# A change to a kernel

A Trainium2 kernel in raw Bass. Each change is traced through the code before it is run; then its result is given, and at the end why.

## The inputs

From the reference program:

~~~python
D_MODEL = 1024
BATCH = 1
SEQ = 512
DEPTH = 2
DEC_BATCH = 8
DEC_SEQ = 4
PAST_LEN = 1024
PAGE_SIZE = 128
N_META = 16
N_MIXERS = 2
N_MLA_LAYERS = (DEPTH + 1) // 2
N_LRU_LAYERS = DEPTH // 2
N_HEADS = 16
Q_LORA = 384
KV_LORA = 256
QK_NOPE = 64
QK_ROPE = 32
V_HEAD = 64
ROPE_THETA = 10000.0
ATTN_SCALE = (QK_NOPE + QK_ROPE) ** -0.5
Q_BLOCK = 128
LRU_WIDTH = D_MODEL
LRU_BLOCKS = 8
LRU_BLOCK = LRU_WIDTH // LRU_BLOCKS
CONV_W = 4
LRU_C = 8.0
D_FF = ((8 * D_MODEL + 3 * 256 - 1) // (3 * 256)) * 256
ALPHA = (2 * DEPTH) ** 0.25
BETA = (8 * DEPTH) ** -0.25
NORM_EPS = 1e-5
kernel_name = 'hybrid_mla_rglru_decoder_step'
~~~

The reference program's inputs, by name, type and shape:

~~~text
x_prompt: float32 [1, 512, 1024]
x_sample: float32 [8, 4, 1024]
cache_latent: float32 [1, 80, 128, 256]
cache_krope: float32 [1, 80, 128, 32]
page_table: int32 [8, 8]
state_lru_h: float32 [1, 8, 1024]
state_conv: float32 [1, 8, 3, 1024]
meta_tokens: float32 [16, 1024]
mla_w_in: float32 [1, 1024, 672]
mla_q_norm: float32 [1, 384]
mla_w_q_up: float32 [1, 384, 1536]
mla_kv_norm: float32 [1, 256]
mla_w_uk: float32 [1, 256, 16, 64]
mla_w_uv: float32 [1, 256, 16, 64]
mla_w_o: float32 [1, 1024, 1024]
lru_w_in: float32 [1, 1024, 2048]
lru_conv_w: float32 [1, 4, 1024]
lru_conv_b: float32 [1, 1024]
lru_w_a: float32 [1, 8, 128, 128]
lru_b_a: float32 [1, 1024]
lru_w_i: float32 [1, 8, 128, 128]
lru_b_i: float32 [1, 1024]
lru_lambda: float32 [1, 1024]
lru_w_o: float32 [1, 1024, 1024]
ffn_w_gu: float32 [2, 1024, 5632]
ffn_w_down: float32 [2, 2816, 1024]
ln_g: float32 [2, 2, 1024]
ln_b: float32 [2, 2, 1024]
~~~

## The kernel

This version passes the check below. Parts that the changes do not touch are left out, as marked.

~~~python
from contextlib import ExitStack
import numpy as np
import concourse.bass as bass
from concourse import mybir
F32 = mybir.dt.float32
F32R = mybir.dt.float32r
BF16 = mybir.dt.bfloat16
I32 = mybir.dt.int32
ALU = mybir.AluOpType
ACT = mybir.ActivationFunctionType
AX = mybir.AxisListType
P = 128
D = 1024
KD = D // P
SEQ, META = 512, 16
NP = SEQ + META
B, TS = 8, 4
NS = B * TS
T = NP + NS
TH = T // 2
HEADS, NOPE, ROPE, VH = 16, 64, 32, 64
QL_R, KV_R = 384, 256
KQ, KC = QL_R // P, KV_R // P
PAST, PAGE = 1024, 128
PAGES = PAST // PAGE
ROWS = HEADS * TS
FF = 2816
FT = FF // P
FH = FT // 2
CONV = 4
ALPHA = (2 * 2) ** 0.25
SCALE = (NOPE + ROPE) ** -0.5
EPS = 1e-5
LRU_C = 8.0
NEG = -1.0e30
PR_AT = (0, 128, 384, 768, 1280, 1808)
XR = T // 5
UP = 3 + NP
UL = UP + B * (3 + TS)
V_G, V_B, V_CW = 0, 32, 64
V_CB, V_BA, V_BI, V_LAM, V_QN, V_KN = 96, 104, 112, 120, 128, 131
NV = 133
C_IN = 0
C_WO = 3
C_FF0 = 7
C_LRU = 37
C_LO = 45
C_FF1 = 49
C_END = 79
W_MAX = FH * 2 * P
W_D = KD * 2 * P
W_LRU = W_D + 2 * P
def chunk_cols(c):
    if C_LRU <= c < C_LO:
        return W_LRU
    for base in (C_FF0, C_FF1):
        if base <= c < base + 30 and (c - base) % 15 >= FH:
            return W_MAX
    return W_D
# ... lines 60 to 73 left out
def above_zero(v):
    return not isinstance(v, int) or v > 0
def trunk(nc, x_prompt, x_sample, cache_latent, cache_krope, page_table, state_lru_h, state_conv, meta_tokens,
# ... lines 77 to 81 left out
    N_POOL = cache_latent.shape[1]
    with ExitStack() as ctx:
        top = [(nc.sbuf_base + 63) // 64 * 64]
        def place(name, shape, dt, at):
            size = int(np.prod(shape[1:])) * (2 if dt == BF16 else 4)
            return nc.alloc_sbuf_tensor_at(name, shape, dt, offset=at), at + (size + 31) // 32 * 32
        def sb(name, shape, dt=F32):
            t, top[0] = place(name, shape, dt, top[0])
            return t
        def area(at, end):
            pos = [at]
            def put(name, shape, dt=F32):
                t, pos[0] = place(name, shape, dt, pos[0])
                assert pos[0] <= end, (name, pos[0], end)
                return t
            return put
# ... lines 98 to 101 left out
        ident = sb("ident", [P, P])
# ... lines 103 to 116 left out
        LIMIT = nc.sbuf_top
        put = area(reg, LIMIT)
# ... lines 119 to 122 left out
        wuv = put("wuv", [P, KC, HEADS * VH])
        wq = [put(f"wq{s}", [P, KQ, P]) for s in range(2)]
        wuk = put("wuk", [P, KC, P])
        K = [put(f"K{s}", [P, NP]) for s in range(2)]
        Q = [put(f"Q{s}", [P, T]) for s in range(2)]
        rt = put("rt", [32, 2, T])
        Vs = [put(f"Vs{s}", [P, 5, VH]) for s in range(2)]
        lat = [put(f"lat{s}", [P, KV_R + ROPE]) for s in range(2)]
        cnew = put("cnew", [NS, KV_R + ROPE])
        late_at = reg + 50000
        qlat = put("qlat", [P, KC, B, HEADS, TS])
        qrot = put("qrot", [P, B, HEADS, TS])
        wukT = put("wukT", [NOPE, KV_R])
        mx = put("mx", [P, 2])
        rsum = put("rsum", [P, 4])
        Ctok = [put(f"Ctok{s}", [P, PAGES, KV_R + ROPE]) for s in range(2)]
        put = area(LIMIT - 28672, LIMIT)
        xin = put("xin", [XR, 5, D])
        prow = put("prow", [P, 2, P])
        srow = put("srow", [32, D])
        cst = put("cst", [P, P + B * NS])
        spt = put("spt", [P, 6, KD])
        put = area(ring_at, ring_end)
        zsq = put("zsq", [P, KQ + KC, T])
        put = area(ring_at, ring_end)
        V = put("V", [P, 5, HEADS * VH])
        Pr = [put(f"Pr{s}", [P, PR_AT[5]]) for s in range(2)]
        PT = put("PT", [P, 4, NP])
        PT4 = put("PT4", [META, META])
        put = area(ring_at, ring_end)
        CT = put("CT", [P, KC, PAST])
        CTR = put("CTR", [P, PAST])
# ... lines 155 to 159 left out
        OL = put("OL", [P, KC, HEADS, B, TS])
        put = area(reg, LIMIT)
# ... lines 162 to 167 left out
        put = area(reg, LIMIT)
        yh = put("yh", [P, KD, T], F32R)
        yl = put("yl", [P, KD, T], F32R)
        U = [put(f"U{s}", [P, UL]) for s in range(2)]
# ... lines 172 to 184 left out
        put = area(LIMIT - 4160, LIMIT)
        hrow = put("hrow", [36, D])
        put = area(reg, LIMIT)
        yrow = [put(f"yrow{s}", [P, D]) for s in range(2)]
        ps = ctx.enter_context(nc.psum_tensor("ps", [P, 8 * 512], F32))
        def pair(j, lo=0, hi=P):
            return ps[lo:hi, 1024 * j:1024 * j + 1024].rearrange("p (h c) -> p h c", h=2)[:, :, 0:TH]
        def halves(ap):
            return ap.rearrange("p (h c) -> p h c", h=2)
        def samples_of(t):
            return t[:, UP:UL].rearrange("p (b s) -> p b s", b=B)[:, :, 0:TS]
        def sem(name):
            return ctx.enter_context(nc.semaphore(name))
# ... lines 198 to 210 left out
        s_v, s_ve, s_vd = sem("v_sum"), sem("v_act"), sem("v_dve")
        wq_in, wuk_in = [sem("wq_in0"), sem("wq_in1")], sem("wuk_in")
        wq_sw, v_cp, q_sum, q_act, q_dve, q_rot = (sem(n) for n in ("wq_sw", "v_cp", "q_sum", "q_act", "q_dve", "q_rot"))
        k_sum, k_act, k_dve = sem("k_sum"), sem("k_act"), sem("k_dve")
        wt_sum, wt_rd, ql_sum, ql_rd = (sem(n) for n in ("wt_sum", "wt_rd", "ql_sum", "ql_rd"))
        sc_sum, sc_max, sc_exp, sc_inv, sc_nrm, pt_sum, pt_rd = (sem(n) for n in (
            "sc_sum", "sc_max", "sc_exp", "sc_inv", "sc_nrm", "pt_sum", "pt_rd"))
        o_sum, o_hi, o_lo = sem("o_sum"), sem("o_hi"), sem("o_lo")
# ... lines 219 to 236 left out
        FFN = [(C_FF0, 0), (C_FF1, 1)]
        @block.sync
        def _(sp):
            def slot_free(c):
                if above_zero(c - 1):
                    sp.wait_ge(lo_ok, c - 1)
            def load(w, cols, c, u):
                slot_free(c)
                K_, W_ = w
                view = raw[u][:, 0:K_ * W_].rearrange("p (k n) -> p k n", k=K_)
                for k0, k1 in (w4 if K_ == KD else w4d):
                    sp.dma_start(view[:, k0:k1, :], cols(k0, k1)).then_inc(raw_in[u], 16)
# ... lines 249 to 253 left out
            sp.dma_start(xin[NP - 4 * XR:XR, 4, :], x_sample.rearrange("b t d -> (b t) d")).then_inc(in_x[4], 16)
            sp.dma_start(ident[:], c_ident).then_inc(in_id, 16)
            win = mla_w_in[0].rearrange("(k p) n -> p k n", p=P)
            for c in range(2):
# ... lines 258 to 268 left out
            sp.dma_start(cst[:, 0:P], c_mask).then_inc(in_cst, 16)
            sp.dma_start(cst[:, P:P + B * NS], c_smask).then_inc(in_cst, 16)
            sp.dma_start(trig[:], c_trig).then_inc(in_att, 16)
            sp.dma_start(wuv[:], mla_w_uv[0].rearrange("(k p) h v -> p k (h v)", p=P)).then_inc(in_att, 16)
# ... lines 273 to 275 left out
            for d0, s0, n in ((0, 512, 160), (160, 656, 16), (176, 640, 16), (192, 0, 64)):
                sp.dma_start(last[:, :, d0:d0 + n], win[:, :, s0:s0 + n]).then_inc(raw_in[0], 16)
            wo = mla_w_o[0].rearrange("(k p) n -> p k n", p=P)
            for j in range(2):
# ... lines 280 to 283 left out
            for u in range(2):
                sp.dma_start(wq[u][:, :, 0:hw], wqv[:, :, hw * u:hw * u + hw]).then_inc(wq_in[u], 16)
            sp.dma_start(wuk[:], wukv[:, :, 0:P]).then_inc(wuk_in, 16)
            def sample_pages(b, u):
                for n in range(PAGES):
                    page = sp.value_load(pages[0:1, bass.ds(b * PAGES + n, 1)], min_val=0, max_val=N_POOL - 1)
                    sp.dma_start(Ctok[u][:, n:n + 1, 0:KV_R],
                                 cache_latent[0, bass.ds(page, 1)].rearrange("a p c -> p a c")).then_inc(pg_in[u], 16)
                    sp.dma_start(Ctok[u][:, n:n + 1, KV_R:KV_R + ROPE],
                                 cache_krope[0, bass.ds(page, 1)].rearrange("a p c -> p a c")).then_inc(pg_in[u], 16)
            sp.wait_ge(s_xt, KD)
            sp.wait_ge(s_pt_, 2)
            sp.wait_ge(s_stt, 1)
            sp.wait_ge(s_cb, 3)
            sp.wait_ge(s_par, 26)
            sp.wait_ge(in_pg, 16)
            for u in range(2):
                sample_pages(u, u)
            with sp.Fori(0, HEADS // 2 - 1) as i:
                for u in range(2):
                    sp.wait_ge(q_sum, i * 2 + (u + 1))
                    sp.dma_start(wq[u][:, :, 0:hw], wqv[:, :, bass.ds(i * (2 * hw) + (u + 2) * hw, hw)]
                                 ).then_inc(wq_in[u], 16)
                sp.wait_ge(wt_sum, i * 2 + 2)
                sp.dma_start(wuk[:], wukv[:, :, bass.ds(i * P + P, P)]).then_inc(wuk_in, 16)
            with sp.Fori(0, B // 2 - 1) as i:
                for u in range(2):
                    sp.wait_ge(d_o, i * 2 + (u + 1))
                    sample_pages(i * 2 + (u + 2), u)
            for j in range(2, 4):
                load((KD, 256), lambda k0, k1: wo[:, k0:k1, 256 * j:256 * j + 256], C_WO + j, (C_WO + j) % 2)
            def load_gu(layer, half, c, j, q, u):
                gu = ffn_w_gu[layer].rearrange("(k p) n -> p k n", p=P)
                slot_free(c)
                view = raw[u][:, 0:W_D].rearrange("p (k n) -> p k n", k=KD)
                col = j * P + half * FH * P
                for k0, k1 in ((0, 4), (4, 8)):
                    sp.dma_start(view[:, k0:k1, 0:P], gu[:, k0:k1, bass.ds(col, P)]).then_inc(raw_in[u], 16)
                    sp.dma_start(view[:, k0:k1, P:2 * P], gu[:, k0:k1, bass.ds(col + FF, P)]).then_inc(raw_in[u], 16)
            def ffn(base, layer):
                for half in range(2):
                    b0 = base + 15 * half
                    chunk_loop(sp, b0, FH, lambda c, j, q, u: load_gu(layer, half, c, j, q, u))
                    dn = ffn_w_down[layer].rearrange("(k p) n -> p k n", p=P)[:, half * FH:(half + 1) * FH, :]
                    chunk_loop(sp, b0 + FH, 4, lambda c, j, q, u: load(
                        (FH, 256), lambda k0, k1: dn[:, k0:k1, bass.ds(j * 256, 256)], c, u), tail=0)
            ffn(*FFN[0])
            lin = lru_w_in[0].rearrange("(k p) n -> p k n", p=P)
            def load_lru(c, j, q, u):
                slot_free(c)
                view = raw[u][:, 0:W_D].rearrange("p (k n) -> p k n", k=KD)
                sp.dma_start(view[:, :, 0:P], lin[:, :, bass.ds(j * P, P)]).then_inc(raw_in[u], 16)
                sp.dma_start(view[:, :, P:2 * P], lin[:, :, bass.ds(j * P + D, P)]).then_inc(raw_in[u], 16)
                for n, w in enumerate((lru_w_a, lru_w_i)):
                    sp.dma_start(raw[u][:, W_D + n * P:W_D + n * P + P].rearrange("p (a n) -> p a n", a=1),
                                 w[0, bass.ds(j, 1)].rearrange("a k n -> k a n")).then_inc(raw_in[u], 16)
# ... lines 340 to 344 left out
            for t in range(5):
# ... lines 346 to 349 left out
                else:
                    sp.dma_start(y_sample.rearrange("b t d -> (b t) d"), yrow[0][0:NS, :]).then_inc(y_out[0], 16)
            sp.wait_ge(y_out[0], 48)
            sp.wait_ge(y_out[1], 32)
        @block.tensor
        def _(pe):
            def dense(jp, u, K_, W_, col, rh, rl, done, first=None):
                hi = wh[u][:, 0:K_ * W_].rearrange("p (k n) -> p k n", k=K_)
                lo = wl[u][:, 0:K_ * W_].rearrange("p (k n) -> p k n", k=K_)
                for k in range(K_):
                    if first is not None:
                        first(k)
                    for n, (w, x) in enumerate(((hi, rh), (hi, rl), (lo, rh))):
                        for h in range(2):
                            mm = pe.matmul(ps[:, 1024 * jp + 512 * h:1024 * jp + 512 * h + TH], w[:, k, col:col + P],
                                           x[:, k, h * TH:(h + 1) * TH], start=(k == 0 and n == 0),
                                           stop=(k == K_ - 1 and n == 2))
                mm.then_inc(done, 1)
            def chunk(c, u, K_, W_, rh, rl, first=None):
                pe.wait_ge(lo_ok, c + 1)
                if above_zero(c):
                    pe.wait_ge(f0_ok, c)
                dense(0, u, K_, W_, 0, rh, rl, t0_ok, first)
                if above_zero(c):
                    pe.wait_ge(f1_ok, c)
                dense(1, u, K_, W_, P, rh, rl, t1_ok)
# ... lines 376 to 386 left out
            pe.wait_ge(in_par, 144)
            pe.transpose(ps[:, 0:96], prow[0:96, 0, :], ident[0:96, 0:96]).then_inc(s_pt_, 1)
            pe.transpose(ps[:, 96:NV], prow[0:NV - 96, 1, :], ident[0:NV - 96, 0:NV - 96]).then_inc(s_pt_, 1)
            pe.wait_ge(s_xe, 6)
            pe.wait_ge(in_st, 32)
# ... lines 392 to 402 left out
            for jp, tiles, o in ((2, range(KQ), 1), (3, range(KQ, KQ + KC), 2)):
# ... lines 404 to 408 left out
                mm.then_inc(s_zms, 1)
            pe.wait_ge(s_z, KQ + KC)
            pe.wait_ge(s_kr, 4)
            for t in range(6):
# ... lines 413 to 418 left out
                pe.transpose(ps[0:n, bank + KV_R:bank + KV_R + ROPE], krs[64:96, t0:t0 + n],
                             ident[64:96, 64:96]).then_inc(s_lt, 1)
            pe.wait_ge(in_att, 32)
            g = 0
            for kt in range(5):
                n = P if kt < 4 else META
                for h in range(2):
                    if g >= 6:
                        pe.wait_ge(s_ve if g % 2 == 0 else s_vd, (g - 6) // 2 + 1)
                    bank = 512 * (2 + g % 6)
                    for k in range(KC):
                        mm = pe.matmul(ps[0:n, bank:bank + 512], z[:, KQ + k, kt * P:kt * P + n],
                                       wuv[:, k, h * 512:(h + 1) * 512], start=(k == 0), stop=(k == KC - 1))
                    mm.then_inc(s_v, 1)
                    g += 1
            def keys(p):
                pe.wait_ge(wuk_in, (p + 1) * 16)
                for h in range(2):
                    for k in range(KC):
                        mm = pe.matmul(ps[:, 512 * h:512 * h + NP // 2], wuk[:, k, :],
                                       z[:, KQ + k, h * (NP // 2):(h + 1) * (NP // 2)], start=(k == 0), stop=(k == KC - 1))
                mm.then_inc(k_sum, 1)
            def queries(h, u, n):
                if n == 0:
                    pe.wait_ge(wq_sw, h * 2 + 2)
                for k in range(KQ):
                    mm = pe.matmul(ps[:, 512 * n:512 * n + TH], wq[u][:, k, :], z[:, k, n * TH:(n + 1) * TH],
                                   start=(k == 0), stop=(k == KQ - 1))
                if n == 1:
                    mm.then_inc(q_sum, 1)
            def scores(h, u, i):
                n = P if i < 4 else META
                bank = 512 * (2 + i % 2)
                if above_zero(h * 5 + (0, 0, 1, 2, 4)[i]):
                    pe.wait_ge(sc_exp, h * 5 + (0, 0, 1, 2, 4)[i])
                w = P * i + n
                q = Q[u][:, P * i:P * i + n]
                if i < 4:
                    pe.matmul(ps[0:n, bank:bank + w], q, K[u][:, 0:w], start=True, stop=False)
                    mm = pe.matmul(ps[0:n, bank + P * i:bank + w], identb[:], maskb[:], start=False, stop=True)
                else:
                    pe.matmul(ps[0:n, 1024:1536], q, K[u][:, 0:512], start=True, stop=True)
                    pe.matmul(ps[0:n, 1536:1536 + n], q, K[u][:, 512:NP], start=True, stop=False)
                    mm = pe.matmul(ps[0:n, 1536:1536 + n], identb[0:n, 0:n], maskb[0:n, 0:n], start=False, stop=True)
                mm.then_inc(sc_sum, 1)
            def turn(h, u, i):
                n = P if i < 4 else META
                pe.wait_ge(sc_nrm, h * 5 + (i + 1))
                if above_zero(h * 6 + max(0, i - 1)):
                    pe.wait_ge(pt_rd, h * 6 + max(0, i - 1))
                bank = 512 * (4 + i % 2)
                for j in range(i + 1):
                    kk = P if j < 4 else META
                    m = P if j == 0 else n
                    at = PR_AT[i] + j * P
                    mm = pe.transpose(ps[0:kk, bank + j * n:bank + j * n + m], Pr[u][0:m, at:at + kk],
                                      ident[0:m, 0:m])
                mm.then_inc(pt_sum, 1)
            def outputs(h, u):
                pe.wait_ge(pt_rd, h * 6 + 6)
                pe.wait_ge(v_cp, h * 2 + 2)
                if above_zero(h):
                    pe.wait_ge(o_lo, h)
                hp = NP // 2
                for j in range(5):
                    kk = P if j < 4 else META
                    for half in range(2):
                        q0 = max(P * j, half * hp)
                        q1 = (half + 1) * hp
                        if q0 >= q1:
                            continue
                        at = 512 * (6 + half) + q0 - half * hp
                        mm = pe.matmul(ps[64 * u:64 * u + VH, at:at + q1 - q0], Vs[u][0:kk, j, :],
                                       PT[:, j, q0:q1] if j < 4 else PT4[:],
                                       start=(j == 0), stop=(j == 4 or (half == 0 and j == 2)))
                mm.then_inc(o_sum, 1)
            def head(p, u, first=False):
                h, v = p * 2 + u, 1 - u
                last = isinstance(h, int) and h == HEADS - 1
                if u == 0:
                    pe.wait_ge(k_act, p + 1)
                    pe.wait_ge(k_dve, p + 1)
                pe.wait_ge(q_act, h + 1)
                pe.wait_ge(q_dve, h + 1)
                for i in range(5):
                    scores(h, u, i)
                    if i == 4 and u == 1 and not last:
                        pe.wait_ge(ql_rd, h + 1)
                        keys(p + 1)
                    if not first:
                        turn(h - 1, v, i)
                    if i == 1:
                        for k in range(KC):
                            mm = pe.transpose(ps[0:NOPE, k * P:(k + 1) * P], wuk[:, k, 64 * u:64 * u + 64], ident[:])
                        mm.then_inc(wt_sum, 1)
                    if i == 3:
                        pe.wait_ge(wt_rd, h + 1)
                        for k in range(KC):
                            mm = pe.matmul(ps[:, 512 + NS * k:512 + NS * (k + 1)], wukT[:, k * P:(k + 1) * P],
                                           Q[u][0:NOPE, NP:T], start=True, stop=True)
                        mm.then_inc(ql_sum, 1)
                if not last:
                    if u == 1:
                        pe.wait_ge(k_act, p + 2)
                        pe.wait_ge(k_dve, p + 2)
                    else:
                        pe.wait_ge(ql_rd, h + 1)
                    for n in range(2):
                        queries(h + 1, v, n)
                if not first:
                    outputs(h - 1, v)
            pe.wait_ge(s_lte, 6)
            keys(0)
            pe.wait_ge(k_act, 1)
            pe.wait_ge(k_dve, 1)
            for n in range(2):
                queries(0, 0, n)
            pe.wait_ge(s_ve, 5)
            pe.wait_ge(s_vd, 5)
            pe.wait_ge(s_kp2, 2)
            pe.wait_ge(s_cb, 3)
            head(0, 0, True)
            with pe.Fori(0, HEADS // 2 - 1) as i:
                head(i, 1)
                head(i + 1, 0)
            head(HEADS // 2 - 1, 1)
            for i in range(5):
                turn(HEADS - 1, 1, i)
            outputs(HEADS - 1, 1)
            def fill(b, u):
                for f in range(6):
                    if f == 0:
# ... lines 551 to 569 left out
            def sample(b, u, nxt):
# ... lines 571 to 591 left out
                for k in range(PAGES):
                    m = P if k == 0 else ROWS
                    pe.transpose(ps[:, 3072 + ROWS * k:3072 + ROWS * k + m], Ps[0:m, k * P:(k + 1) * P],
                                 ident[0:m, 0:m])
                pe.transpose(ps[0:NS, 3584:3584 + ROWS], Ps[0:ROWS, PAST:PAST + NS], ident[0:ROWS, 0:ROWS]).then_inc(d_pt, 1)
                pe.wait_ge(d_pa, b + 1)
                pe.wait_ge(d_pd, b + 1)
# ... lines 599 to 624 left out
            def norm(n):
                pe.wait_ge(n_acc, 7 * (n + 1))
                for h in range(2):
                    mm = pe.matmul(ps[:, 2048 + 512 * h:2048 + 512 * h + TH], ones[:, 0, :],
                                   acc[:, h * TH:(h + 1) * TH], start=True, stop=True)
                mm.then_inc(n_mean, 1)
                for k in range(KD):
                    pe.wait_ge(n_sq, KD * n + k + 1)
                    for h in range(2):
                        mm = pe.matmul(ps[:, 3072 + 512 * h:3072 + 512 * h + TH], ones[:, 0, :],
                                       sq[k % 2][:, h * TH:(h + 1) * TH], start=(k == 0), stop=(k == KD - 1))
                    mm.then_inc(n_var, 1)
            def ffn(base, layer, n):
                for half in range(2):
                    b0 = base + 15 * half
                    chunk_loop(pe, b0, FH, lambda c, j, q, u: chunk(
                        c, u, KD, 256, xh, xl, lambda k: pe.wait_ge(n_lo, KD * (n + 1) + k + 1)))
                    pe.wait_ge(m_l, (layer * 2 + half + 1) * FH)
                    chunk_loop(pe, b0 + FH, 4, lambda c, j, q, u: chunk(c, u, FH, 256, hh, hl), tail=0)
# ... lines 644 to 687 left out
        def _(act):
            def split(c, q, u, w):
                act.wait_ge(raw_in[u], q * 64 + 64)
                if above_zero(c - 1):
                    act.wait_ge(t1_ok, c - 1)
                act.activation(wh[u][:, 0:w], raw[u][:, 0:w], ACT.Copy).then_inc(hi_ok, 1)
            def split_next(c, q, u, w):
                if isinstance(c, int):
                    split(c + 1, (c + 1) // 2, (c + 1) % 2, chunk_cols(c + 1))
                else:
                    split(c + 1, q + u, 1 - u, w)
            for k in range(KD):
                act.wait_ge(s_xe, k + 1)
                act.activation(xh[:, k, :], xT[:, k, :], ACT.Copy).then_inc(s_xh0, 1)
            split(0, 0, 0, W_D)
            act.wait_ge(s_par, 2)
            act.activation(spt[:, 1, :], spt[:, 0, :], ACT.Exp).then_inc(s_parA, 1)
            for c in range(3):
                if c < 2:
                    split_next(c, 0, 0, 0)
                act.wait_ge(t0_ok, c + 1)
                act.activation(halves(z[:, 2 * c, :]), pair(0), ACT.Copy).then_inc(f0_ok, 1)
            act.wait_ge(t1_ok, 3)
            for n in range(KQ + KC):
# ... lines 712 to 718 left out
            for t in range(6):
# ... lines 720 to 724 left out
                act.activation(dst[0:n, :], ps[0:n, 512 * (t % 2):512 * (t % 2) + KV_R + ROPE],
                               ACT.Copy).then_inc(s_lte, 1)
            for g in range(0, 10, 2):
                kt, h = g // 2, g % 2
                n = P if kt < 4 else META
                act.wait_ge(s_v, g + 1)
                bank = 512 * (2 + g % 6)
                act.activation(V[0:n, kt, h * 512:(h + 1) * 512], ps[0:n, bank:bank + 512], ACT.Copy).then_inc(s_ve, 1)
            def exp(h, u, i):
                n = P if i < 4 else META
                w = P * i + n
                act.wait_ge(sc_max, h * 5 + (i + 1))
                act.activation(Pr[u][0:n, PR_AT[i]:PR_AT[i] + w], ps[0:n, 512 * (2 + i % 2):512 * (2 + i % 2) + w],
                               ACT.Exp, bias=mx[0:n, i % 2:i % 2 + 1],
                               accum_out=rsum[0:n, i % 2:i % 2 + 1]).then_inc(sc_exp, 1)
            def read_pt(h, i):
                n = P if i < 4 else META
                m = min(i + 1, 4)
                bank = 512 * (4 + i % 2)
                act.wait_ge(pt_sum, h * 5 + (i + 1))
                act.activation(PT[:, 0:m, P * i:P * i + n],
                               ps[:, bank:bank + m * n].rearrange("p (j q) -> p j q", j=m), ACT.Copy).then_inc(pt_rd, 1)
                if i == 4:
                    act.activation(PT4[:], ps[0:META, bank + 4 * n:bank + 5 * n], ACT.Copy).then_inc(pt_rd, 1)
            def read_k(p):
                act.wait_ge(k_sum, p + 1)
                act.activation(K[0][0:NOPE, :].rearrange("p (h c) -> p h c", h=2), pair(0, 0, 64)[:, :, 0:NP // 2],
                               ACT.Copy).then_inc(k_act, 1)
            def read_q(h, u):
                act.wait_ge(q_sum, h + 1)
                if above_zero(h - 1):
                    act.wait_ge(q_rot, h - 1)
                act.activation(halves(Q[u][0:NOPE, :]), pair(0, 0, 64), ACT.Copy, scale=SCALE).then_inc(q_act, 1)
            def outputs_hi(h, p, u):
                act.wait_ge(o_sum, h + 1)
                dst = xh[64 * u:64 * u + 64, bass.ds(p, 1), 0:NP].rearrange("p a (h c) -> p (a h) c", h=2)
                act.activation(dst, pair(3, 64 * u, 64 * u + 64)[:, :, 0:NP // 2], ACT.Copy).then_inc(o_hi, 1)
            def head(p, u, first=False):
                h, v = p * 2 + u, 1 - u
                last = isinstance(h, int) and h == HEADS - 1
                for i in range(5):
                    exp(h, u, i)
                    if i == 4 and u == 1 and not last:
                        read_k(p + 1)
                    if not first:
                        read_pt(h - 1, i)
                    if i == 1:
                        act.wait_ge(wt_sum, h + 1)
                        act.activation(wukT[:], ps[0:NOPE, 0:KV_R], ACT.Copy).then_inc(wt_rd, 1)
                if not last:
                    read_q(h + 1, v)
                if not first:
                    outputs_hi(h - 1, p + (u - 1), v)
            read_k(0)
            read_q(0, 0)
            head(0, 0, True)
            with act.Fori(0, HEADS // 2 - 1) as i:
                head(i, 1)
                head(i + 1, 0)
            head(HEADS // 2 - 1, 1)
            for i in range(5):
                read_pt(HEADS - 1, i)
            outputs_hi(HEADS - 1, HEADS // 2 - 1, 1)
            def fills(b):
                for n, f in enumerate((0, 2, 4, 5)):
                    act.wait_ge(d_fill, b * 6 + (f + 1))
                    bank = 512 * (4 + f % 2)
                    dst = CT[:, f // 2, 0:512] if f < 4 else CTR[64:96, 512 * (f % 2):512 * (f % 2) + 512]
                    act.activation(dst, ps[0:dst.shape[0], bank:bank + 512], ACT.Copy).then_inc(d_fa, 1)
            def sample(b, u, last):
                act.wait_ge(d_max, b + 1)
                act.activation(Ps[0:ROWS, :], ps[0:ROWS, 0:PAST + NS], ACT.Exp, bias=mx[0:ROWS, 0:1],
                               accum_out=rsum[0:ROWS, 0:1]).then_inc(d_exp, 1)
                if not last:
                    fills(b + 1)
                act.wait_ge(d_pt, b + 1)
                act.activation(PTs[:].rearrange("p j r -> p (j r)"), ps[:, 3072:3584], ACT.Copy).then_inc(d_pa, 1)
                act.wait_ge(d_o, b + 1)
                act.activation(OL[:, 0, :, bass.ds(b, 1), :].rearrange("p h a t -> p h (a t)"),
                               ps[:, 1536:1536 + ROWS].rearrange("p (h t) -> p h t", t=TS), ACT.Copy).then_inc(d_oa, 1)
            fills(0)
            with act.Fori(0, B // 2 - 1) as i:
# ... lines 807 to 810 left out
            act.wait_ge(d_v, 1)
            act.activation(xh[:, :, NP:T], ps[:, 0:KD * NS].rearrange("p (k t) -> p k t", k=KD), ACT.Copy).then_inc(d_vh, 1)
            split(C_WO, C_WO // 2, C_WO % 2, W_D)
            chunk_loop(act, C_WO, 4, lambda c, j, q, u: split_next(c, q, u, W_D))
            def norm(n, final=False):
# ... lines 816 to 822 left out
                for k in range(KD):
                    act.wait_ge(n_t, KD * n + k + 1)
                    bias = vec[:, V_B + KD * n + k:V_B + KD * n + k + 1]
                    dst = xT if final else xh
                    act.activation(dst[:, k, :], xT[:, k, :], ACT.Identity, bias=bias).then_inc(n_hi, 1)
            def up(base, layer, half, c, j, q, u):
                split_next(c, q, u, W_D)
                act.wait_ge(t0_ok, c + 1)
                act.activation(halves(sg[u][:]), pair(0), ACT.Silu).then_inc(f0_ok, 1)
                act.wait_ge(f1_ok, c + 1)
                act.activation(hh[:, bass.ds(j, 1), :].rearrange("p a t -> p (a t)"), ht[u][:], ACT.Copy).then_inc(m_h, 1)
            def ffn(base, layer):
                for half in range(2):
                    b0 = base + 15 * half
                    chunk_loop(act, b0, FH, lambda c, j, q, u: up(b0, layer, half, c, j, q, u))
                    for c in range(b0 + FH, b0 + 15):
                        if c + 1 < C_END:
                            split_next(c, 0, 0, 0)
# ... lines 841 to 843 left out
            def tail(j, u):
                act.wait_ge(r_v, j + 1)
                act.activation(th[u][:], th[u][:], ACT.Sqrt).then_inc(r_sq, 1)
            def tail_y(j, u):
                act.wait_ge(r_y, j * 2 + 2)
                act.activation(yh[:, bass.ds(j, 1), :].rearrange("p a t -> p (a t)"), gel[u][:], ACT.Copy).then_inc(r_yh, 1)
            def col(t, n, j):
                return t[:, bass.ds(j + n, 1)]
# ... lines 852 to 907 left out
        def _(dve):
            def split(c, u, w):
                dve.wait_ge(hi_ok, c + 1)
                dve.tensor_tensor(wl[u][:, 0:w], raw[u][:, 0:w], wh[u][:, 0:w].bitcast(F32),
                                  ALU.subtract).then_inc(lo_ok, 1)
            def split_next(c, u, w):
                if isinstance(c, int):
                    split(c + 1, (c + 1) % 2, chunk_cols(c + 1))
                else:
                    split(c + 1, 1 - u, w)
# ... lines 918 to 935 left out
            def step(ins):
                steps[0] += 1
                ins.then_inc(s_par, 1)
                dve.wait_ge(s_par, steps[0])
# ... lines 940 to 960 left out
            for c in range(3):
# ... lines 962 to 964 left out
                if c < 2:
                    dve.tensor_copy(halves(z[:, 2 * c + 1, :]), pair(1)).then_inc(f1_ok, 1)
            dve.wait_ge(in_att, 32)
            dve.tensor_tensor(halves(rt[:, 0, :]), pair(1, 0, 32), halves(trig[0:32, :]), ALU.mult).then_inc(s_kr, 1)
            dve.tensor_tensor(halves(rt[:, 1, :]), pair(1, 32, 64), halves(trig[32:64, :]), ALU.mult).then_inc(f1_ok, 1)
            dve.wait_ge(f1_ok, 3)
            dve.wait_ge(s_kr, 1)
            for r in (64, 96):
                dve.tensor_tensor(krs[r:r + 32, :], rt[:, 0, :], rt[:, 1, :], ALU.add).then_inc(s_kr, 1)
            for n in range(2):
                dve.wait_ge(s_zms, n + 1)
                dve.tensor_scalar(halves(stat[:, n, :]), pair(2 + n), EPS, None, ALU.add).then_inc(s_zeps, 1)
            for n in range(2):
                dve.wait_ge(s_zroot, n + 1)
# ... lines 979 to 991 left out
            def top_score(h, i):
                n = P if i < 4 else META
                w = P * i + n
                dve.wait_ge(sc_sum, h * 5 + (i + 1))
                dve.tensor_reduce(mx[0:n, i % 2:i % 2 + 1], ps[0:n, 512 * (2 + i % 2):512 * (2 + i % 2) + w], AX.X,
                                  ALU.max, negate=True).then_inc(sc_max, 1)
            def normalise(h, u, i):
                n = P if i < 4 else META
                w = P * i + n
                dve.wait_ge(sc_exp, h * 5 + (i + 1))
                dve.reciprocal(rsum[0:n, 2 + i % 2:3 + i % 2], rsum[0:n, i % 2:i % 2 + 1]).then_inc(sc_inv, 1)
                dve.wait_ge(sc_inv, h * 5 + (i + 1))
                p = Pr[u][0:n, PR_AT[i]:PR_AT[i] + w]
                dve.tensor_scalar(p, p, rsum[0:n, 2 + i % 2:3 + i % 2], None, ALU.mult).then_inc(sc_nrm, 1)
            def read_k(p):
                dve.wait_ge(k_sum, p + 1)
                dve.tensor_copy(K[1][0:NOPE, :].rearrange("p (h c) -> p h c", h=2),
                                pair(0, 64, P)[:, :, 0:NP // 2]).then_inc(k_dve, 1)
            def read_q(h, u):
                dve.wait_ge(q_sum, h + 1)
                if above_zero(h - 1):
                    dve.wait_ge(q_rot, h - 1)
                dve.tensor_tensor(halves(Q[u][64:P, :]), pair(0, 64, P), halves(trig[64:P, :]), ALU.mult).then_inc(q_dve, 1)
            def outputs_lo(h, p, u):
                dve.wait_ge(o_hi, h + 1)
                rows = slice(64 * u, 64 * u + 64)
                dst = xl[rows, bass.ds(p, 1), 0:NP].rearrange("p a (h c) -> p (a h) c", h=2)
                hi = xh[rows, bass.ds(p, 1), 0:NP].rearrange("p a (h c) -> p (a h) c", h=2)
                dve.tensor_tensor(dst, pair(3, 64 * u, 64 * u + 64)[:, :, 0:NP // 2], hi.bitcast(F32),
                                  ALU.subtract).then_inc(o_lo, 1)
            def head(p, u, first=False):
                h, v = p * 2 + u, 1 - u
                last = isinstance(h, int) and h == HEADS - 1
                for i in range(5):
                    top_score(h, i)
                    if i >= 1:
                        normalise(h, u, i - 1)
                dve.wait_ge(ql_sum, h + 1)
                for k in range(KC):
                    dst = qlat[:, k, :, bass.ds(h, 1), :].rearrange("p b a t -> p b (a t)")
                    ins = dve.tensor_copy(dst, ps[:, 512 + NS * k:512 + NS * (k + 1)].rearrange("p (b t) -> p b t", t=TS))
                ins.then_inc(ql_rd, 1)
                if u == 1 and not last:
                    read_k(p + 1)
                normalise(h, u, 4)
                if not last:
                    read_q(h + 1, v)
                if not first:
                    outputs_lo(h - 1, p + (u - 1), v)
            for u in range(2):
                dve.memset(Pr[u][:, PR_AT[4]:PR_AT[5]], 0.0)
            read_k(0)
            read_q(0, 0)
            head(0, 0, True)
            with dve.Fori(0, HEADS // 2 - 1) as i:
                head(i, 1)
                head(i + 1, 0)
            head(HEADS // 2 - 1, 1)
            outputs_lo(HEADS - 1, HEADS // 2 - 1, 1)
            def fills(b):
                for n, f in enumerate((1, 3, 4, 5)):
                    dve.wait_ge(d_fill, b * 6 + (f + 1))
                    if f >= 4:
                        dve.wait_ge(d_fa, b * 4 + (f - 1))
                    bank = 512 * (4 + f % 2)
                    dst = CT[:, f // 2, 512:1024] if f < 4 else CTR[96:P, 512 * (f % 2):512 * (f % 2) + 512]
                    dve.tensor_copy(dst, ps[0:dst.shape[0], bank:bank + 512]).then_inc(d_fd, 1)
            def sample(b, u, last):
                dve.wait_ge(d_s, b + 1)
                dve.tensor_reduce(mx[0:ROWS, 0:1], ps[0:ROWS, 0:PAST + NS], AX.X, ALU.max, negate=True).then_inc(d_max, 1)
                dve.wait_ge(d_exp, b + 1)
                dve.reciprocal(rsum[0:ROWS, 2:3], rsum[0:ROWS, 0:1]).then_inc(d_inv, 1)
# ... lines 1064 to 1067 left out
                dve.wait_ge(d_pt, b + 1)
                dve.tensor_copy(PTn[:], ps[0:NS, 3584:3584 + ROWS]).then_inc(d_pd, 1)
                dve.wait_ge(d_o, b + 1)
                dve.tensor_copy(OL[:, 1, :, bass.ds(b, 1), :].rearrange("p h a t -> p h (a t)"),
                                ps[:, 3712:3712 + ROWS].rearrange("p (h t) -> p h t", t=TS)).then_inc(d_od, 1)
            dve.memset(Ps[64:P, 0:P], 0.0)
            fills(0)
# ... lines 1075 to 1083 left out
            def residual(c, j, u, w, scale):
                if not (isinstance(c, int) and c + 1 == C_END):
                    split_next(c, u, w)
                for s, (done, free) in enumerate(((t0_ok, f0_ok), (t1_ok, f1_ok))):
                    dve.wait_ge(done, c + 1)
                    x = xT[:, bass.ds(j * 2 + s, 1), :].rearrange("p a (h c) -> p (a h) c", h=2)
                    if scale:
                        ins = dve.scalar_tensor_tensor(x, x, ALPHA, pair(s), ALU.mult, ALU.add)
                    else:
                        ins = dve.tensor_tensor(x, x, pair(s), ALU.add)
                    ins.then_inc(free, 1)
            chunk_loop(dve, C_WO, 4, lambda c, j, q, u: residual(c, j, u, W_D, True))
            def norm(n, final=False):
                dve.wait_ge(n_mean, n + 1)
                for k in range(KD):
                    dve.tensor_tensor(halves(xT[:, k, :]), halves(xT[:, k, :]), pair(2), ALU.subtract).then_inc(n_dev, 1)
                dve.wait_ge(n_var, KD * (n + 1))
                dve.tensor_scalar(halves(stat[:, 0, :]), pair(3), EPS, None, ALU.add).then_inc(n_eps, 1)
                dve.wait_ge(n_root, n + 1)
                dve.reciprocal(stat[:, 0, :], stat[:, 1, :]).then_inc(n_inv, 1)
# ... lines 1104 to 1114 left out
            def up(layer, half, c, j, q, u):
                split_next(c, u, W_D)
                dve.wait_ge(f0_ok, c + 1)
                dve.wait_ge(t1_ok, c + 1)
                dve.tensor_tensor(halves(ht[u][:]), halves(sg[u][:]), pair(1), ALU.mult).then_inc(f1_ok, 1)
                dve.wait_ge(m_h, j + (layer * 2 + half) * FH + 1)
                row = lambda t: t[:, bass.ds(j, 1), :].rearrange("p a t -> p (a t)")
                dve.tensor_tensor(row(hl), ht[u][:], row(hh).bitcast(F32), ALU.subtract).then_inc(m_l, 1)
            def ffn(base, layer):
                for half in range(2):
                    b0 = base + 15 * half
                    chunk_loop(dve, b0, FH, lambda c, j, q, u: up(layer, half, c, j, q, u))
                    for j in range(4):
                        residual(b0 + FH + j, j, 0, 0, half == 0)
# ... lines 1129 to 1150 left out
            def tail_y(j, u):
                dve.wait_ge(r_yh, j + 1)
                row = lambda t: t[:, bass.ds(j, 1), :].rearrange("p a t -> p (a t)")
                dve.tensor_tensor(row(yl), gel[u][:], row(yh).bitcast(F32), ALU.subtract).then_inc(r_yl, 1)
# ... lines 1155 to 1224 left out
            def swap(u):
                pool.tensor_copy(wq[u][:, :, 96:112], wq[u][:, :, 80:96]).then_inc(wq_sw, 1)
                pool.tensor_copy(wq[u][:, :, 112:128], wq[u][:, :, 64:80]).then_inc(wq_sw, 1)
            def values(h, u):
                pool.tensor_copy(Vs[u][:, 0:4, :], V[:, 0:4, bass.ds(h * VH, VH)]).then_inc(v_cp, 1)
                pool.tensor_copy(Vs[u][0:META, 4, :], V[0:META, 4, bass.ds(h * VH, VH)]).then_inc(v_cp, 1)
            def rotary(h, u):
                pool.wait_ge(q_dve, h + 1)
                pool.wait_ge(q_act, h + 1)
                pool.tensor_copy(qrot[:, :, bass.ds(h, 1), :].rearrange("p b a t -> p b (a t)"),
                                 Q[u][:, NP:T].rearrange("p (b t) -> p b t", t=TS)).then_inc(q_rot, 1)
# ... lines 1236 to 1252 left out
            def sample_q(b, u):
                pool.tensor_copy(qs[u][:], qlat[:, :, bass.ds(b, 1), :, :].rearrange("p k a h t -> p k (a h t)")).then_inc(d_q, 1)
                pool.tensor_copy(qrs[u][:], qrot[:, bass.ds(b, 1), :, :].rearrange("p a h t -> p (a h t)")).then_inc(d_q, 1)
# ... lines 1256 to 1264 left out
            def total(base, n):
                for k in range(1, KD):
                    c = base + k // 2
                    pool.wait_ge(f0_ok, c + 1)
                    if k % 2:
                        pool.wait_ge(f1_ok, c + 1)
                    if k > 1:
                        pool.wait_ge(n_acc, 7 * n + k - 1)
                    pool.tensor_tensor(acc[:], xT[:, 0, :] if k == 1 else acc[:], xT[:, k, :], ALU.add).then_inc(n_acc, 1)
            def bias(n):
                for k in range(KD):
                    pool.wait_ge(n_hi, KD * n + k + 1)
                    pool.wait_ge(n_lo, KD * (n + 1) + k + 1)
                    g = V_B + KD * n + k
                    pool.tensor_scalar(xT[:, k, :], xT[:, k, :], vec[:, g:g + 1], None, ALU.add).then_inc(n_x, 1)
# ... lines 1280 to 1286 left out
            def pads(j, u):
                if above_zero(j - 1):
                    pool.wait_ge(r_cv, j * 3 - 3)
                pool.tensor_copy(U[u][:, UP:UL].rearrange("p (b s) -> p b s", b=B)[:, :, 0:3],
                                 stT[:, bass.ds(j, 1), 0:24].rearrange("p a (b s) -> p (a b) s", b=B)).then_inc(r_pad, 1)
            def history(c, j, u):
                pool.wait_ge(f0_ok, c + 1)
                pool.tensor_copy(hist[:, bass.ds(j, 1), 0:3].rearrange("p a s -> p (a s)"), U[u][:, UP - 3:UP])
                pool.tensor_copy(hist[:, bass.ds(j, 1), 3:27].rearrange("p a (b s) -> p (a b) s", b=B),
                                 U[u][:, UP:UL].rearrange("p (b s) -> p b s", b=B)[:, :, 4:7]).then_inc(r_hc, 1)
# ... lines 1297 to 1310 left out
            def lru(c, j, q, u):
                pads(j, u)
                history(c, j, u)
                if above_zero(j):
                    states(j - 1, 1 - u)
# ... lines 1316 to 1329 left out
def constants():
    half = ROPE // 2
    freqs = np.float32(10000.0) ** (-np.arange(half, dtype=np.float32) / np.float32(half))
    pos = np.concatenate([np.arange(NP), np.tile(PAST + np.arange(TS), B)]).astype(np.float32)
# ... lines 1334 to 1345 left out
_INS = ["x_prompt", "x_sample", "cache_latent", "cache_krope", "page_table", "state_lru_h", "state_conv",
# ... lines 1347 to 1349 left out
_OUTS = [(1, SEQ, D), (B, TS, D), (1, 1, NP, KV_R), (1, 1, NP, ROPE), (1, B, TS, KV_R), (1, B, TS, ROPE),
         (1, 1, D), (1, 1, CONV - 1, D), (1, B, D), (1, B, CONV - 1, D)]
def kernel(**inputs):
# ... lines 1353 to 1360 left out
    for name, a in arrays.items():
        args.append(nc.dram_tensor(name, a.shape, mybir.dt.from_np(a.dtype), kind="ExternalInput").ap())
    for i, shape in enumerate(_OUTS):
        args.append(nc.dram_tensor(f"out_{i}", shape, F32, kind="ExternalOutput").ap())
# ... lines 1365 to 1368 left out
~~~

## The check

Each version is built for the chip and then run in the instruction-level simulator with its race detector on. The run must end, and the outputs must be finite and agree with the reference within bounds. A version can fail by a data race, a semaphore race, a deadlock, NaN or inf, wrong values, a read of memory that it has not written, or a refusal by the build. The simulator fills memory that was never written with NaN and refuses most reads of bytes that still belong to an earlier tile. The race detector takes semaphore waits and drains, with what follows from them, as order. Queue order serves between TensorE's matmuls and transposes, except in the row-tile case below; on another engine it does not order a compute instruction's write after an earlier compute instruction's read, whatever the distance. It also counts as data races, when nothing orders them, two engines on one PSUM bank and 32-partition quadrant, reads included; two matmuls from different row tiles of one tiling mode into one bank and quadrant; and two Pool instructions in which different Q7 cores both read or both write the same 16 partitions, the cores being counted from each operand's start partition. A wait on an engine's compute instruction covers its earlier compute instructions. Most reads of SBUF or PSUM bytes last written under another tensor's name are refused, padding included.

## Change 1, to the kernel above

~~~diff
--- before.py
+++ after.py
@@ -132,7 +132,7 @@
         late_at = reg + 50000
         qlat = put("qlat", [P, KC, B, HEADS, TS])
         qrot = put("qrot", [P, B, HEADS, TS])
-        wukT = put("wukT", [NOPE, KV_R])
+        wukT = [put(f"wukT{s}", [NOPE, KV_R]) for s in range(2)]
         mx = put("mx", [P, 2])
         rsum = put("rsum", [P, 4])
         Ctok = [put(f"Ctok{s}", [P, PAGES, KV_R + ROPE]) for s in range(2)]
@@ -301,11 +301,12 @@
                 sample_pages(u, u)
             with sp.Fori(0, HEADS // 2 - 1) as i:
                 for u in range(2):
+                    if u == 0:
+                        sp.wait_ge(wt_sum, i + 1)
+                        sp.dma_start(wuk[:], wukv[:, :, bass.ds(i * P + P, P)]).then_inc(wuk_in, 16)
                     sp.wait_ge(q_sum, i * 2 + (u + 1))
                     sp.dma_start(wq[u][:, :, 0:hw], wqv[:, :, bass.ds(i * (2 * hw) + (u + 2) * hw, hw)]
                                  ).then_inc(wq_in[u], 16)
-                sp.wait_ge(wt_sum, i * 2 + 2)
-                sp.dma_start(wuk[:], wukv[:, :, bass.ds(i * P + P, P)]).then_inc(wuk_in, 16)
             with sp.Fori(0, B // 2 - 1) as i:
                 for u in range(2):
                     sp.wait_ge(d_o, i * 2 + (u + 1))
@@ -433,9 +434,11 @@
                     g += 1
             def keys(p):
                 pe.wait_ge(wuk_in, (p + 1) * 16)
+                if above_zero(p):
+                    pe.wait_ge(o_lo, p * 2 - 1)
                 for h in range(2):
                     for k in range(KC):
-                        mm = pe.matmul(ps[:, 512 * h:512 * h + NP // 2], wuk[:, k, :],
+                        mm = pe.matmul(ps[:, 512 * (6 + h):512 * (6 + h) + NP // 2], wuk[:, k, :],
                                        z[:, KQ + k, h * (NP // 2):(h + 1) * (NP // 2)], start=(k == 0), stop=(k == KC - 1))
                 mm.then_inc(k_sum, 1)
             def queries(h, u, n):
@@ -502,30 +505,29 @@
                 pe.wait_ge(q_dve, h + 1)
                 for i in range(5):
                     scores(h, u, i)
-                    if i == 4 and u == 1 and not last:
-                        pe.wait_ge(ql_rd, h + 1)
-                        keys(p + 1)
                     if not first:
                         turn(h - 1, v, i)
-                    if i == 1:
+                    if i == 0 and u == 0:
                         for k in range(KC):
-                            mm = pe.transpose(ps[0:NOPE, k * P:(k + 1) * P], wuk[:, k, 64 * u:64 * u + 64], ident[:])
+                            mm = pe.transpose(ps[:, k * P:(k + 1) * P], wuk[:, k, :], ident[:])
                         mm.then_inc(wt_sum, 1)
-                    if i == 3:
-                        pe.wait_ge(wt_rd, h + 1)
+                    if i == 1 and u == 1 and not last:
+                        keys(p + 1)
+                    if i == 2:
+                        pe.wait_ge(wt_rd, p + 1)
                         for k in range(KC):
-                            mm = pe.matmul(ps[:, 512 + NS * k:512 + NS * (k + 1)], wukT[:, k * P:(k + 1) * P],
+                            mm = pe.matmul(ps[:, 512 + NS * k:512 + NS * (k + 1)], wukT[u][:, k * P:(k + 1) * P],
                                            Q[u][0:NOPE, NP:T], start=True, stop=True)
                         mm.then_inc(ql_sum, 1)
+                    if i == 3 and not last:
+                        queries(h + 1, v, 0)
                 if not last:
-                    if u == 1:
+                    pe.wait_ge(ql_rd, h + 1)
+                    queries(h + 1, v, 1)
+                if not first:
+                    if u == 1 and not last:
                         pe.wait_ge(k_act, p + 2)
                         pe.wait_ge(k_dve, p + 2)
-                    else:
-                        pe.wait_ge(ql_rd, h + 1)
-                    for n in range(2):
-                        queries(h + 1, v, n)
-                if not first:
                     outputs(h - 1, v)
             pe.wait_ge(s_lte, 6)
             keys(0)
@@ -748,7 +750,7 @@
                     act.activation(PT4[:], ps[0:META, bank + 4 * n:bank + 5 * n], ACT.Copy).then_inc(pt_rd, 1)
             def read_k(p):
                 act.wait_ge(k_sum, p + 1)
-                act.activation(K[0][0:NOPE, :].rearrange("p (h c) -> p h c", h=2), pair(0, 0, 64)[:, :, 0:NP // 2],
+                act.activation(K[0][0:NOPE, :].rearrange("p (h c) -> p h c", h=2), pair(3, 0, 64)[:, :, 0:NP // 2],
                                ACT.Copy).then_inc(k_act, 1)
             def read_q(h, u):
                 act.wait_ge(q_sum, h + 1)
@@ -765,12 +767,15 @@
                 for i in range(5):
                     exp(h, u, i)
                     if i == 4 and u == 1 and not last:
+                        act.wait_ge(sc_sum, h * 5 + 5)
                         read_k(p + 1)
                     if not first:
                         read_pt(h - 1, i)
-                    if i == 1:
-                        act.wait_ge(wt_sum, h + 1)
-                        act.activation(wukT[:], ps[0:NOPE, 0:KV_R], ACT.Copy).then_inc(wt_rd, 1)
+                    if i == 0 and u == 0:
+                        act.wait_ge(wt_sum, p + 1)
+                        for s in range(2):
+                            ins = act.activation(wukT[s][:], ps[64 * s:64 * s + 64, 0:KV_R], ACT.Copy)
+                        ins.then_inc(wt_rd, 1)
                 if not last:
                     read_q(h + 1, v)
                 if not first:
@@ -1006,7 +1011,7 @@
             def read_k(p):
                 dve.wait_ge(k_sum, p + 1)
                 dve.tensor_copy(K[1][0:NOPE, :].rearrange("p (h c) -> p h c", h=2),
-                                pair(0, 64, P)[:, :, 0:NP // 2]).then_inc(k_dve, 1)
+                                pair(3, 64, P)[:, :, 0:NP // 2]).then_inc(k_dve, 1)
             def read_q(h, u):
                 dve.wait_ge(q_sum, h + 1)
                 if above_zero(h - 1):
@@ -1026,11 +1031,13 @@
                     top_score(h, i)
                     if i >= 1:
                         normalise(h, u, i - 1)
-                dve.wait_ge(ql_sum, h + 1)
-                for k in range(KC):
-                    dst = qlat[:, k, :, bass.ds(h, 1), :].rearrange("p b a t -> p b (a t)")
-                    ins = dve.tensor_copy(dst, ps[:, 512 + NS * k:512 + NS * (k + 1)].rearrange("p (b t) -> p b t", t=TS))
-                ins.then_inc(ql_rd, 1)
+                    if i == 2:
+                        dve.wait_ge(ql_sum, h + 1)
+                        for k in range(KC):
+                            dst = qlat[:, k, :, bass.ds(h, 1), :].rearrange("p b a t -> p b (a t)")
+                            src = ps[:, 512 + NS * k:512 + NS * (k + 1)].rearrange("p (b t) -> p b t", t=TS)
+                            ins = dve.tensor_copy(dst, src)
+                        ins.then_inc(ql_rd, 1)
                 if u == 1 and not last:
                     read_k(p + 1)
                 normalise(h, u, 4)
~~~

### Trace

1. The diff, hunk by hunk.
- `wukT` becomes two [64, 256] tiles, adding one KiB per partition after `qrot`.
- SP: the `wuk` reload moves ahead of the `wq` reloads, with wait `wt_sum >= i + 1`.
- PE `keys(p)`: output moves from banks 0 and 1 to banks 6 and 7; wait `o_lo >= p * 2 - 1` is added for p > 0; the `ql_rd` wait ahead of the call goes.
- PE `head`: one [128,128] transpose pair per p at i == 0, u == 0 (bank 0); `keys(p + 1)` at i == 1, u == 1; the `qlat` product at i == 2 (bank 1); `queries` half 0 at i == 3; half 1 after `ql_rd`; `k_act`/`k_dve` waits moved before `outputs`.
- ACT: `read_k` reads pair 3 and gains a `sc_sum` wait; `wukT` is copied once per p for both heads.
- DVE: `read_k` reads pair 3; the `qlat` copies move to i == 2.

2. `wuk` reload. SP waits `wt_sum >= i + 1`; `wt_sum` now rises once per p. At i = 0, value 1 is the transpose in head(0,0), and `keys(0)` precedes it on PE, so both readers of block 0 are done. At i = 6, value 7 is head(6,0), and block 7 is loaded. The last value, 8, has no reload. `keys(p)` waits `(p + 1) * 16`, which fits eight loads. Closed.

3. The transpose pair and `wukT`. Output `ps[:, k * P:(k + 1) * P]` is 256 columns of bank 0. Its previous contents are the half 0 query sum of head h, read by `read_q` on ACT and DVE; PE waits `q_act` and `q_dve` at h + 1 at head entry. ACT copies partitions 0-63 and 64-127 into `wukT[0]` and `wukT[1]` at partition 0; one output and one PSUM input is legal for that engine. `wt_rd` rides on the second copy and PE waits `wt_rd >= p + 1`, so both tiles are written before use. Overwriting them for p + 1 follows a `wt_sum` wait that covers the earlier product of head(p,1). Closed by that wait.

4. The `qlat` product and split queries. Bank 1 is free at i == 2 because `q_act`/`q_dve` h + 1 covered its query half. Half 0 at i == 3 writes bank 0: for u = 0 `wt_rd` has been waited at i == 2; for u = 1 its last readers are covered at entry. Half 1 waits `ql_rd >= h + 1` before bank 1. `q_sum` still fires on half 1. DVE copies after `top_score(h, 2)`, and PE reaches the product after `turn(h - 1, v, 2)`, which needs only the previous head's `sc_nrm` and `pt_rd`. No cycle there.

5. `keys(0)`: who used banks 6 and 7 before? `pair(3)` begins at column 3072, which is bank 6. The value products just before use `bank = 512 * (2 + g % 6)`, so g = 4 sits in bank 6 and g = 5 in bank 7. ACT reads g = 0, 2, 4, 6, 8, incrementing `s_ve`; the third increment is the read of bank 6.

PE's waits in that loop are `(g - 6) // 2 + 1`: g = 6 waits `s_ve` 1, g = 7 `s_vd` 1, g = 8 `s_ve` 2, g = 9 `s_vd` 2. These cover only g = 0 to 3.

6. Does anything between the loop and `keys(0)` order the g = 4 read before the new write? PE runs `pe.wait_ge(s_lte, 6)`, then `keys(0)`. The `s_lte` increments printed on ACT stand before its value loop, so they do not cover a later read. Inside `keys(0)`, `wuk_in >= 16` belongs to the load SP issues before its `s_xt` wait; no printed line there waits on `s_ve`. `above_zero(0)` is false, so the new `o_lo` wait is skipped. The waits `s_ve >= 5` and `s_vd >= 5` stand after `keys(0)` and `queries(0, 0, n)`.

The first matmul of `keys(0)` therefore writes `ps[:, 3072:3336]` with nothing ordering it after ACT's read of `ps[0:n, 3072:3584]`. The old target, banks 0 and 1, was covered by `s_lte`; the move lost that. The Trainium skill's PSUM page says TensorE and ScalarE on one bank and quadrant at once collide, and that hardware does not arbitrate. This is an unordered write after read on any schedule. The DVE loop for odd g is left out, but bank 6 on ACT suffices.

7. The added `o_lo` count in the first loop trip. Head(0,1) has p = 0, u = 1, h = 1, and calls `keys(1)` at i == 1, which waits `o_lo >= 1`. `o_lo` rises once per `outputs_lo(h)`, which needs `o_hi` and hence `o_sum` of `outputs(h)`. `outputs(0)` is issued on PE at the end of that same head(0,1), after `keys(1)`. Head(0,0) with `first=True` issues none. So `o_lo` is 0 and PE waits for something behind itself.

A middle trip, p = 3: the wait is `o_lo >= 7`, while outputs issued so far are heads 0 to 5, giving 6. The count is one too high throughout, as `outputs(h)` waiting `o_lo >= h` confirms one increment per head. This blocks for ever, provided the run reaches it.

8. Remaining places. `read_k` on ACT uses partitions 0-63 of banks 6 and 7 and DVE uses 64-127, different quadrants. `outputs(h - 1)` waits `k_act` and `k_dve` at p + 2 for u = 1, so the key sums are read before the banks are reused. K is overwritten after scores of i == 4: ACT's added `sc_sum` wait covers PE's reads, and DVE has passed `top_score(h, 4)`. Those close.

9. Ranking. Two faults stand: the unordered bank 6 reuse in `keys(0)`, before any head begins, and the `o_lo` wait in head(0,1), which never completes. The race comes first in execution and follows from the missing ordering, independent of timing. A check that finds the cycle before running would give the deadlock instead. The forecast is a data race on the PSUM bank, with the hang as the second possibility.

Verdict before the run: it fails with a data race (chance of passing: 2 in 100).

### Result

The version failed with a data race.

~~~text
PsumBankConflict: PSUM bank conflict (core 0): PE WRITE(ps) and the earlier Activation READ(ps) both use PSUM bank 6, partitions 0-31, and nothing orders them: the earlier instruction is Activation instruction #31 and engine PE is only synchronized with Activation instructions through #30.
Prior Instruction I-6253 : ACT Activation wait:S[v_sum]>=5 out=[dt.float32@V_100_set+2048:[[5120, 128], [1, 512]]] in=[dt.float32@ps_set+3072:[[4096, 128], [1, 512]], 0, 1, 0] func=ActivationFunctionType.Copy  update:S[v_act]++1
Current Instruction I-2031 :  PE Matmult wait:S[wuk_in]>=16 out=[dt.float32@ps_set+3072:[[4096, 128], [1, 264]]] in=[dt.float32@z_68_set+1680:[[2800, 128], [1, 264]], dt.float32@wuk_75_set:[[256, 128], [1, 128]]] start_tensor_calc=True stop_tensor_calc=False tile_size=(128, 128) tile_position=(0, 0) 
~~~

## Trying a fix

Steps 5 and 6 found this race: PE `I-2031` of `keys(0)` writes bank 6 while Activation's `v_sum` >= 5 read, #31, is uncovered (#30). Step 7 found the wrong `o_lo` count behind it. The value waits must precede `keys(0)`, covering bank 7 too, and the count must drop to `p * 2 - 2`.

~~~diff
--- before.py
+++ after.py
@@ -436,5 +436,5 @@
                 pe.wait_ge(wuk_in, (p + 1) * 16)
                 if above_zero(p):
-                    pe.wait_ge(o_lo, p * 2 - 1)
+                    pe.wait_ge(o_lo, p * 2 - 2)
                 for h in range(2):
                     for k in range(KC):
@@ -531,4 +531,6 @@
                     outputs(h - 1, v)
             pe.wait_ge(s_lte, 6)
+            pe.wait_ge(s_ve, 5)
+            pe.wait_ge(s_vd, 5)
             keys(0)
             pe.wait_ge(k_act, 1)
@@ -536,6 +538,4 @@
             for n in range(2):
                 queries(0, 0, n)
-            pe.wait_ge(s_ve, 5)
-            pe.wait_ge(s_vd, 5)
             pe.wait_ge(s_kp2, 2)
             pe.wait_ge(s_cb, 3)
~~~

All ten value reads now precede `keys(0)`. In head(p, 1), `keys(p + 1)` waits for `o_lo` at 2p, exactly the outputs issued by then, and `o_lo` follows `o_hi`, so both readers of banks 6 and 7 are covered; the first trip waits for zero, as `turn` already does for `pt_rd`. Remaining risks are a left-out wait that still counts `wt_sum` or `wt_rd` per head, and Pool's left-out head loop. A pass is likelier than not. Chance of passing: 85 in 100.

The patched version passed the check.

The run confirms that the race is gone and that the run ends, not that either hunk suffices alone; the patched version was not run on a chip. The patch cures both faults and keeps the change. It gives up the overlap of `keys(0)` with the last value reads: counts of 3 would cover banks 6 and 7. That five `s_vd` increments cover DVE's reads rests on its left-out loop.

## Why change 1 failed

The deciding rule comes from the Trainium skill's PSUM page: TensorE writing a bank and quadrant that ScalarE reads collides, without arbitration, and readers mostly get wrong data. Before the change `keys(0)` used banks 0 and 1, which `s_lte` protected. On a chip the values read can therefore be wrong if the two accesses overlap (not run).

The rule for the count: a wait must not ask for an increment that depends on an instruction that stands behind the wait on the waiting engine.

The trace in hindsight. The forecast was right, and steps 5 and 6 decided it. The bank 7 half rests on the DVE loop that is left out, as step 6 says.

Step 7's second fault is not settled by the message, and the unpatched count was not run without the race. It holds by recount. The patched version does not have it: `p * 2 - 2` gives 0 for `keys(1)` and 2 for `keys(2)`, when no outputs and those of heads 0 and 1 have been issued.

To carry over. When a matmul's output moves to other PSUM banks, recount for the new banks which last accesses by other engines the existing waits cover, also for a first call ahead of the loop; recount too any semaphore threshold added, from the first trip that uses it.
